# A change to a kernel

A Trainium2 kernel in raw Bass. Each change is traced through the code before it is run; then its result is given, and at the end why.

## The inputs

From the reference program:

~~~python
D_MODEL = 2048
BATCH = 1
SEQ = 256
DEPTH = 1
MLA_HEADS = D_MODEL // 128
Q_LORA = 512
KV_LORA = 512
NOPE_DIM = 128
ROPE_DIM = 64
V_DIM = 128
ROPE_THETA = 10000.0
Q_BLOCK = 128
MASK_VALUE = -1e30
HGRN_HEADS = D_MODEL // 128
HGRN_DK = 128
HGRN_DV = 128
HGRN_K = HGRN_HEADS * HGRN_DK
HGRN_V = HGRN_HEADS * HGRN_DV
CHUNK = 64
MIN_FORGET = 1e-30
D_FF = ((8 * D_MODEL // 3 + 255) // 256) * 256
CONV_WIDTH = 3
EPS = 1e-6
IN_SPLITS = (Q_LORA, KV_LORA, ROPE_DIM, HGRN_K, HGRN_K, HGRN_V, HGRN_V, D_MODEL, D_MODEL)
IN_WIDTH = sum(IN_SPLITS)
kernel_name = "hybrid_mla_hgrn2_convffn_trunk"
_drawn_inputs = setup_inputs
def setup_inputs(seed: int = 0) -> dict:
    key = jax.random.key(seed)
    ks = jax.random.split(key, 24)
    f32 = jnp.float32
    def nrm(k, shape, scale):
        return jax.random.normal(k, shape, f32) * scale
    def gain(k, shape):
        return 1.0 + 0.02 * jax.random.normal(k, shape, f32)
    res_scale = (2.0 * DEPTH) ** -0.5
    x = jax.random.normal(ks[0], (BATCH, SEQ, D_MODEL), f32)
    offsets = jax.random.randint(ks[1], (BATCH, 1), 0, 4096, dtype=jnp.int32)
    positions = offsets + jnp.arange(SEQ, dtype=jnp.int32)[None, :]
    return {
        "x": x,
        "positions": positions,
        "attn_norm_g": gain(ks[2], (DEPTH, D_MODEL)),
        "w_in": nrm(ks[3], (DEPTH, D_MODEL, IN_WIDTH), D_MODEL ** -0.5),
        "q_norm_g": gain(ks[4], (DEPTH, Q_LORA)),
        "w_uq": nrm(ks[5], (DEPTH, Q_LORA, MLA_HEADS * (NOPE_DIM + ROPE_DIM)), Q_LORA ** -0.5),
        "kv_norm_g": gain(ks[6], (DEPTH, KV_LORA)),
        "w_ukv": nrm(ks[7], (DEPTH, KV_LORA, MLA_HEADS * (NOPE_DIM + V_DIM)), KV_LORA ** -0.5),
        "hgrn_lb_logits": nrm(ks[8], (DEPTH, HGRN_K), 0.5),
        "hgrn_out_norm_g": gain(ks[9], (DEPTH, HGRN_DV)),
        "w_branch_a": nrm(ks[10], (DEPTH, MLA_HEADS * V_DIM, D_MODEL), (MLA_HEADS * V_DIM) ** -0.5),
        "w_branch_b": nrm(ks[11], (DEPTH, HGRN_V, D_MODEL), HGRN_V ** -0.5),
        "w_out": nrm(ks[12], (DEPTH, D_MODEL, D_MODEL), D_MODEL ** -0.5 * res_scale),
        "ffn_norm_g": gain(ks[13], (DEPTH, D_MODEL)),
        "w_up": nrm(ks[14], (DEPTH, D_MODEL, 2 * D_FF), D_MODEL ** -0.5),
        "conv_w": nrm(ks[15], (DEPTH, CONV_WIDTH, 2 * D_FF), CONV_WIDTH ** -0.5),
        "conv_b": nrm(ks[16], (DEPTH, 2 * D_FF), 0.01),
        "w_down": nrm(ks[17], (DEPTH, D_FF, D_MODEL), D_FF ** -0.5 * res_scale),
        "final_norm_g": gain(ks[18], (D_MODEL,)),
    }
def setup_inputs(seed=0):
    import zlib
    import numpy as np
    out = dict(_drawn_inputs(seed))
    spreads = {}
    factors = {'attn_norm_g': 7.205,
     'q_norm_g': 8.0,
     'kv_norm_g': 8.0,
     'hgrn_out_norm_g': 8.0,
     'ffn_norm_g': 18.154,
     'conv_b': 37.34,
     'final_norm_g': 8.095}
    for name, (base, spread) in spreads.items():
        noise = np.random.default_rng([zlib.crc32(name.encode()), seed]).standard_normal(out[name].shape)
        drawn = base * np.exp(spread * noise) if base else spread * noise
        out[name] = __import__('jax').numpy.asarray(drawn.astype(out[name].dtype))
    for name, factor in factors.items():
        out[name] = (out[name] * factor).astype(out[name].dtype)
    return out
~~~

## The kernel

This version passes the check below. Parts that the changes do not touch are left out, as marked.

~~~python
from contextlib import ExitStack
import numpy as np
import concourse.bass as bass
from concourse import mybir
F32 = mybir.dt.float32
F32R = mybir.dt.float32r
I32 = mybir.dt.int32
ALU = mybir.AluOpType
ACT = mybir.ActivationFunctionType
AX = mybir.AxisListType
P = 128
SEQ = 256
T = SEQ // P
D = 2048
# ... lines 15 to 19 left out
N = 512
EPS = 1e-6
MIN_FORGET = 1e-30
SCALE = float(NOPE + ROPE) ** -0.5
MASKED = -1e30
# ... lines 25 to 30 stand in the diff
GROUP_CHUNKS = KT // 2
FF_GROUPS = D_FF // 256
FF_KT = D_FF // P
UP_PAIRS = FF_GROUPS // 2
DOWN_CHUNKS = FF_KT // 2
# ... lines 36 to 40 left out
GROUP_GA = GROUP_Q0 + 4 * QUADS
GROUP_OUT = GROUP_GA + 8
G_ATTN, G_Q, G_KV, G_FFN, LOGITS, G_HGRN, CONV = 0, 16, 20, 24, 40, 56, 184
N_PARAMS = CONV + 4 * 4 * FF_GROUPS
C_IDENT, C_CAUSAL, C_SCAN, C_FREQ = 0, 128, 512, 1536
# ... lines 46 to 49 left out
    def plus(self, n):
        return Count(self.k + n, self.per, self.i, self.first)
# ... lines 52 to 63 left out
def wait(eng, sem, count):
    if count.least() <= 0:
        assert count.per == 0 or count.i is None, "a wait that may be void inside a loop"
        return
    eng.wait_ge(sem, count.value())
# ... lines 69 to 78 left out
def chunks(src, n, after=None, form="tokens", columns=N, nk=2):
# ... lines 80 to 84 left out
def hgrn_new(i):
    return {
        7: [("hf_out",)],
        17: [("hq_out", 2), ("forget", i)],
        19: [("log_forget",)],
        21: [("cumsum",)],
        23: [("hi_out",)],
# ... lines 92 to 100 stand in the diff
    table.setdefault(24, []).extend([("operand", "rec", 0, i), ("operand", "rec", 1, i)])
    return table
def merged(*tables):
    out = {}
    for table in tables:
        for k, steps in table.items():
            out.setdefault(k, []).extend(steps)
    return out
def pick(table, start, n=GROUP_CHUNKS):
    return {k - start: s for k, s in table.items() if start <= k < start + n}
# ... lines 111 to 119 stand in the diff
        if not old and g == 0:
            mine = merged({k: [("operand", "h", k + 2, 0)] for k in range(GROUP_CHUNKS - 2)}, mine)
            lags = {c: min(1, GROUP_CHUNKS - 1 - c) for c in range(GROUP_CHUNKS)}
            yield from with_lags(chunks("h", GROUP_CHUNKS, mine, form), lags)
        else:
            yield from chunks("h", GROUP_CHUNKS, mine, form)
# ... lines 126 to 130 left out
def branch_b_first():
    table = merged(hgrn_old(QUADS - 1), {
# ... lines 133 to 142 left out
    yield from chunks("rec", GROUP_CHUNKS, {
        0: [("kr_turn",)],
        2: [("kpe_turn",)],
        3: [("operand", "ckv", 0, 0), ("operand", "ckv", 1, 0)],
        7: [("branch_b", 0, 0, GROUP_GB)]}, "features")
    yield from chunks("rec", GROUP_CHUNKS, {7: [("branch_b", 1, 1, GROUP_GB + 1)]}, "features")
def branch_b_second():
    for g in range(2):
# ... lines 151 to 159 stand in the diff
def attention_section():
    for j in range(QUADS):
        s = 7 * j
        yield from chunks("cq", 2, {0: list(heads_at(s)), 1: [*heads_at(s + 1), ("q_out", j)]}, "features")
        yield from chunks("cq", 1, {0: [*heads_at(s + 2), ("q_rope", j)]}, columns=256, nk=4)
        yield from chunks("ckv", 2, {
# ... lines 166 to 170 left out
def branch_a(first):
    slot = 7 * QUADS
    for g in range(2):
        table = {k: list(heads_at(slot + g * GROUP_CHUNKS + k)) if first else [] for k in range(GROUP_CHUNKS)}
# ... lines 175 to 180 left out
    for g in range(2):
        j = g if first else 2 + g
        table = {7: [("branch_a", g, j, GROUP_GA + (0 if first else 4) + g)]}
# ... lines 184 to 186 left out
def out_section():
    yield ("merge", 3)
    for j in range(4):
        table = {7: [("x2_out", j)]}
# ... lines 191 to 194 left out
def up_first():
    table = {0: [("h2_norm",)], 1: [("operand", "h2", 6, 0)], 2: [("operand", "h2", 7, 0)],
# ... lines 197 to 204 left out
def down_section():
    last = FF_GROUPS - 1
    for j in range(4):
        table = {DOWN_CHUNKS - 1: [("y_out", j)]}
# ... lines 209 to 241 left out
def walk(eng, at, do):
    for make, first, end in SECTIONS:
        if first is None:
            for step in make(None):
                if step[0] in do:
                    do[step[0]](*step[1:])
                at.passed(step)
            continue
        rate = {}
        for step in make(0):
            for name in names_of(step):
                rate[name] = rate.get(name, 0) + 1
        if not any(step[0] in do for step in make(0)):
            for name, n in rate.items():
                at.done[name] = at.done.get(name, 0) + n * (end - first)
            continue
        before = dict(at.done)
        with eng.Fori(first, end) as i:
            at.rate, at.i, at.first = rate, i, first
            for step in make(i):
                if step[0] in do:
                    do[step[0]](*step[1:])
                at.passed(step)
        at.rate, at.i, at.first = {}, None, 0
        at.done = {n: before.get(n, 0) + rate.get(n, 0) * (end - first) for n in {*before, *rate}}
def build(nc, weights, x, params, consts, level_masks, positions, final_gain, out):
    with ExitStack() as ctx:
        def sem(name):
            return ctx.enter_context(nc.semaphore(name))
        arena_bytes = 212480
        base = -(-nc.sbuf_base // 32) * 32
        ctx.enter_context(nc.sbuf_tensor("arena", [P, arena_bytes // 4], F32))
# ... lines 274 to 285 left out
        merged, _ = place("merged", o, [4, T, N])
        tokens, o = place("tokens", o, [T, D])
        piece, o = place("piece", o, [2, N])
        par, o = place("par", o, [N_PARAMS])
        ident, o = place("ident", o, [P])
        factor_diag, _ = place("factor_diag", o, [T, P])
        causal, o = place("causal", o, [3 * P])
        factor_row, _ = place("factor_row", o, [SEQ])
        cos2, o = place("cos2", o, [T, ROPE])
        sin2, o = place("sin2", o, [T, ROPE])
        ones, _ = place("ones", o, [P])
        kpeT, o = place("kpeT", o, [SEQ])
        sq_sum, o = place("sq_sum", o, [T, 4])
        stat, o = place("stat", o, [T, 4])
        root, o = place("root", o, [T, 4])
        rstd, o = place("rstd", o, [T, 4])
# ... lines 302 to 313 left out
        forget, o = place("forget", o, [4, SEQ])
# ... lines 315 to 319 left out
        junk, _ = place("junk", o, [T, D])
# ... lines 321 to 324 left out
        scan_mask, o = place("scan_mask", o, [4, SEQ])
        lmask, o = place("lmask", o, [len(LEVELS), P], I32)
# ... lines 327 to 335 left out
        latent, _ = place("latent", rest, [T, N])
        gate_a, _ = place("gate_a", latents, [2, T, N])
        angle, o = place("angle", gate_b_at, [4, T, 32])
        freq, o = place("freq", o, [32])
        logit, o = place("logit", o, [4, HEADS])
        pos_i, _ = place("pos_i", o, [T], I32)
# ... lines 342 to 349 left out
        probs, o = place("probs", o, [2, 3 * P])
# ... lines 351 to 359 left out
        x2_squares, _ = place("x2_squares", shared, [T, N])
# ... lines 361 to 367 left out
        result, _ = place("result", o, [T, D])
        acc = ctx.enter_context(nc.psum_tensor("acc", [P, 2, T, N], F32))
        turn = ctx.enter_context(nc.psum_tensor("turn", [P, 2, N], F32))
        misc = ctx.enter_context(nc.psum_tensor("misc", [P, 2, N], F32))
        raw_in = [sem(f"raw_in{s}") for s in range(RING)]
        hi_made, lo_made, chunk_used = sem("hi_made"), sem("lo_made"), sem("chunk_used")
        acc_read = [sem("acc_read0"), sem("acc_read1")]
        turn_full, misc_full = sem("turn_full"), sem("misc_full")
        turn_read = [sem("turn_read0"), sem("turn_read1")]
        misc_read = [sem("misc_read0"), sem("misc_read1")]
        operand_hi, operand_lo = sem("operand_hi"), sem("operand_lo")
        x_in = [sem("x_in0"), sem("x_in1")]
        par_in, const_in, scan_in, lmask_in = sem("par_in"), sem("const_in"), sem("scan_in"), sem("lmask_in")
        causal_in, freq_in, pos_in = sem("causal_in"), sem("freq_in"), sem("pos_in")
        x_again_in, gain_in, stored = sem("x_again_in"), sem("gain_in"), sem("stored")
        squares, means, roots, normed0, normed1 = (
            sem("squares"), sem("means"), sem("roots"), sem("normed0"), sem("normed1"))
        inverses = sem("inverses")
        bounds_exp, bounds_done, sines = sem("bounds_exp"), sem("bounds_done"), sem("sines")
        forget_bounded, logs, cumsummed = sem("forget_bounded"), sem("logs"), sem("cumsummed")
        decay_diff, decay_exp, factors = sem("decay_diff"), sem("decay_exp"), sem("factors")
        gate_scaled, mix_squared, mix_mean, mix_root, rec_made = (
            sem("gate_scaled"), sem("mix_squared"), sem("mix_mean"), sem("mix_root"), sem("rec_made"))
        lat_squared, lat_mean, lat_root, lat_inverse = (
            sem("lat_squared"), sem("lat_mean"), sem("lat_root"), sem("lat_inverse"))
        rope_key, maxima, exps, inverted, probs_made, att_hi = (
            sem("rope_key"), sem("maxima"), sem("exps"), sem("inverted"), sem("probs_made"), sem("att_hi"))
        rope_query = sem("rope_query")
        diag_made, factors_out = sem("diag_made"), sem("factors_out")
        tap0, taps, silu_made, product, act_hi, act_lo = (
            sem("tap0"), sem("taps"), sem("silu_made"), sem("product"), sem("act_hi"), sem("act_lo"))
        pool_own = sem("pool_own")
# ... lines 400 to 406 stand in the diff
                    "act": (actT_hi, actT_lo)}
        targets = {"h": "h", "h2": "h", "rec": "rec", "cq": "cq", "ckv": "ckv"}
        rows_of = {"h": tokens, "h2": tokens, "rec": rec, "cq": latent, "ckv": latent}
# ... lines 410 to 415 left out
        def halves(ap, h):
            v = ap.rearrange("p a s -> p (a s)").rearrange("p (m two h) -> p m two h", two=2, h=h)
            return v[:, :, 0, :], v[:, :, 1, :]
# ... lines 419 to 434 stand in the diff
                    load(s, r * RING + s)
            for n in range(N_CHUNKS // RING * RING, N_CHUNKS):
                sp.wait_ge(lo_made, n + 1 - RING)
                load(n % RING, n)
            for part in range(2):
                for t in range(T):
                    sp.wait_ge(result_ready[t], part + 1)
                    cols = slice(part * (D // 2), (part + 1) * (D // 2))
                    sp.dma_start(out[t * P:(t + 1) * P, cols], result[:, t, cols]).then_inc(stored, 16)
            sp.wait_ge(stored, 16 * 2 * T)
        @block.tensor
        def _(pe):
            at = At()
            p_bank = {}
            def chunk(src, k0, nk, columns, lag, form, first, last):
# ... lines 450 to 455 left out
                if first:
                    wait(pe, acc_read[b], g.over(2))
                    if src == "att":
                        for m in range(2):
                            wait(pe, misc_read[m], at["misc"].plus(1 - m).over(2).plus(1))
                if lag is not None:
# ... lines 462 to 465 left out
                    else:
                        wait(pe, operand_lo, at["operand"].plus(-lag))
                for k in range(nk if form == "features" else 0):
                    for c in range(0, columns, P):
                        width = min(P, columns - c)
                        half, at_col = c // (2 * P), c % (2 * P) // P * SEQ
                        to = acc[0:width, b, half, at_col:at_col + SEQ]
# ... lines 473 to 478 left out
                for k in range(nk if form == "tokens" else 0):
                    for t in range(T):
                        x_h = hi[:, k0 + k, t * P:(t + 1) * P]
                        x_l = lo[:, k0 + k, t * P:(t + 1) * P]
                        to = acc[:, b, t, 0:columns]
# ... lines 484 to 492 left out
            def turns(b, pieces):
                for q, (src, rows) in enumerate(pieces):
                    ins = pe.transpose(turn[0:rows, b, q * P:(q + 1) * P], src, ident[:])
                ins.then_inc(turn_full, 1)
# ... lines 497 to 505 stand in the diff
                    pe.wait_ge(acc_read[g % 2], g // 2 + 1)
                elif kind == "rec":
                    wait(pe, rec_made, at["mix_norm"])
# ... lines 509 to 523 left out
                pe.wait_ge(rope_key, 1)
                turns(b, [(kpe_tok[:, t, :], P) for t in range(T)])
            def level(n, p):
                m = at["misc"]
# ... lines 528 to 534 stand in the diff
                    wait(pe, acc_read[g.mod(2)], g.over(2).plus(1))
                for a in range(2):
                    head = 2 * p + a
                    if h == 2 * CHUNK:
                        ins = pe.matmul(misc[:, b, a * P:(a + 1) * P], f[:, head, 0:P], f[:, head, P:2 * P],
                                        start=True, stop=True)
                        continue
                    for t in range(T):
                        cols, q = slice(t * P, (t + 1) * P), 2 * a + t
# ... lines 544 to 550 left out
                ins.then_inc(misc_full, 1)
            def mix(t):
# ... lines 553 to 557 left out
                for h in range(4):
                    to = misc[:, b, h * P:(h + 1) * P]
                    cols = slice(h * P, (h + 1) * P)
# ... lines 561 to 572 left out
            def scores(h):
# ... lines 574 to 582 left out
                for t in range(T):
                    to = misc[:, b, 0:P] if t == 0 else misc[:, b, P:3 * P]
# ... lines 585 to 589 left out
            def p_turn(h):
# ... lines 591 to 594 left out
            def pv(h):
# ... lines 596 to 600 left out
                cols = slice(a * P, (a + 1) * P)
# ... lines 602 to 605 left out
            def row_scale():
                b = at["misc"].mod(2)
                wait(pe, misc_read[b], at["misc"].over(2).plus(1))
# ... lines 609 to 611 left out
                ins.then_inc(misc_full, 1)
            walk(pe, at, dict(chunk=chunk, operand=operand, kr_turn=kr_turn, kpe_turn=kpe_turn,
                              level=level, mix=mix, qp_turn=qp_turn, scores=scores, p_turn=p_turn, pv=pv,
                              row_scale=row_scale))
        @block.scalar
        def _(act):
# ... lines 618 to 630 left out
            def split():
                n = at["split"]
                slot = n.mod(RING)
                wait(act, raw_in[slot], n.over(RING).plus(1).times(16))
# ... lines 635 to 651 stand in the diff
                hi = operands[targets[kind]][0]
                kt = bass.ds(i * 4 + 2 * p, 2) if kind == "rec" else slice(2 * p, 2 * p + 2)
                wait(act, turn_read[b], u.over(2).plus(1))
                act.activation(hi[:, kt, :].rearrange("p k s -> p (k s)"), piece[:, s.mod(2), :],
                               ACT.Copy).then_inc(operand_hi, 1)
            def tables_step():
                act.wait_ge(bounds_exp, 2)
                act.activation(sin2[:, :, 0:32], angle[:, 2], ACT.Sin, scale=-1.0)
                act.activation(sin2[:, :, 32:64], angle[:, 2], ACT.Sin)
                act.activation(cos2[:, :, 0:32], angle[:, 3], ACT.Sin)
                act.activation(cos2[:, :, 32:64], angle[:, 3], ACT.Sin).then_inc(sines, 1)
            def bounds():
                act.wait_ge(bounds_exp, 3)
                act.activation(logit[:, 1, :], logit[:, 0, :], ACT.Exp).then_inc(bounds_done, 1)
            def hf_out():
                from_acc(heads_rows(forget[:]), ACT.Sigmoid)
            def hq_out(since):
                from_acc(heads_rows(qq[:]), ACT.Silu, [(misc_full, at["misc"])], since)
            def log_forget():
                wait(act, forget_bounded, at["forget"])
                act.activation(fac[:, 0], fac[:, 0], ACT.Ln)
                act.activation(fac[:, 1], fac[:, 1], ACT.Ln, scale=SPAN).then_inc(logs, 1)
            def hi_out():
                from_acc(hv[:], ACT.Copy)
            def hg_out():
                from_acc(hgate[:], ACT.Silu, [(rec_made, at["mix_norm"])])
            def decay(n):
                wait(act, decay_diff, at["decay"].plus(1))
                act.activation(fac[:, n % 2], fac[:, n % 2], ACT.Exp).then_inc(decay_exp, 1)
            def mix(t):
                m = at["misc"]
                wait(act, misc_full, m.plus(1))
                act.activation(square[:, t, :], misc[:, m.mod(2), :], ACT.Square).then_inc(mix_squared, 1)
            def mix_norm():
                wait(act, mix_mean, at["mix_norm"].plus(1))
                act.activation(root[:], means4[:], ACT.Sqrt).then_inc(mix_root, 1)
# ... lines 688 to 692 left out
            def latent_step(w):
# ... lines 694 to 704 left out
                act.activation(latent[:, 1, :], acc[:, b, 1, :], ACT.Copy,
                               scale=rstd[:, 1, 1:2]).then_inc(acc_read[b], 1)
# ... lines 707 to 720 left out
            def scores(h):
# ... lines 722 to 727 left out
            def p_turn(h):
                from_turn(probsT[:, h % 2, :], ACT.Copy, 3 * P)
            def pv(h):
                m = at["misc"]
                wait(act, misc_full, m.plus(1))
                act.activation(attT_hi[:, h, :], misc[:, m.mod(2), 0:SEQ], ACT.Copy).then_inc(att_hi, 1)
# ... lines 734 to 737 left out
            def merge(j):
                wait(act, chunk_used, at["chunk"].plus(-2))
                wait(act, merged_made, Count(j + 1))
                act.activation(merged_hi[:, 4 * j:4 * j + 4, :], merged[:, j].rearrange("p t (h s) -> p (t h) s", s=SEQ),
                               ACT.Copy).then_inc(merged_his, 1)
            def squares_of(junk_rows, j):
                g = at["group"].k - 1
                act.wait_ge(acc_read[g % 2], g // 2 + 1)
                for t in range(T):
                    act.activation(junk_rows[:, t, :], tokens[:, t, j * N:(j + 1) * N], ACT.Square,
                                   accum_out=sq_sum[:, t, j:j + 1]).then_inc(squares, 1)
            def x2_squares_of(j):
                squares_of(x2_squares, j)
# ... lines 751 to 757 stand in the diff
                wait(act, product, at["ff_gate"])
                for p in range(2):
                    for f in range(2):
                        taps_at = conv_taps(i, g, p, f)
                        ins = act.activation(yconv[:, p, f, :], uT[:, 2 * p + f, :], ACT.Identity,
                                             scale=par[:, bass.ds(taps_at + 2, 1)],
                                             bias=par[:, bass.ds(taps_at + 3, 1)])
                ins.then_inc(tap0, 1)
            def ff_gate(i, g):
# ... lines 767 to 769 left out
                act.activation(actT_hi[:, bass.ds(i * 4 + 2 * g, 2), :].rearrange("p k s -> p (k s)"), prod[:],
                               ACT.Copy).then_inc(act_hi, 1)
            def load_final_gain():
# ... lines 773 to 791 stand in the diff
                               q_out=q_out, k_out=k_out, v_out=v_out, qp_turn=qp_turn, merge=merge,
                               scores=scores, p_turn=p_turn, pv=pv, reload_x=reload_x, x2_out=x2_squares_of,
                               h2_norm=h2_norm, conv=conv, ff_gate=ff_gate, y_out=y_squares_of,
                               load_final_gain=load_final_gain, final=final))
        @block.vector
        def _(dve):
# ... lines 798 to 802 left out
            def split():
                n = at["split"]
                slot = n.mod(RING)
                wait(dve, hi_made, n.plus(1))
                dve.tensor_tensor(w_lo[:, slot, :], raw[:, slot, :], f32(w_hi[:, slot, :]),
# ... lines 808 to 832 stand in the diff
            def row_scale():
                m = at["misc"]
                wait(dve, misc_full, m.plus(1))
                dve.tensor_copy(factor_row[:], misc[:, m.mod(2), 0:SEQ]).then_inc(factors_out, 1)
            def up_out():
                b, _ = acc_here()
# ... lines 839 to 847 left out
            def operand(kind, p, i):
# ... lines 849 to 854 left out
                if kind in gains:
                    g0 = gains[kind] + 2 * p
                    dve.wait_ge(par_in, 16)
                    dve.tensor_tensor(piece[:, s.mod(2), :].rearrange("p (k s) -> p k s", k=2),
                                      turn[:, b, :].rearrange("p (k s) -> p k s", k=2),
                                      par[:, g0:g0 + 2].unsqueeze(2).to_broadcast([P, 2, SEQ]),
                                      ALU.mult).then_inc(turn_read[b], 1)
# ... lines 862 to 866 left out
            def tables_step():
# ... lines 868 to 878 left out
                dve.wait_ge(pos_in, 16)
                dve.wait_ge(freq_in, 16)
# ... lines 881 to 884 left out
                own(dve.tensor_scalar(angle[:, 1], angle[:, 0], 1.0 / two_pi, rounder, ALU.mult, ALU.add))
                own(dve.tensor_scalar(angle[:, 1], angle[:, 1], -rounder, None, ALU.add))
                for c in (c1, c2, c3):
                    own(dve.scalar_tensor_tensor(out=angle[:, 0], in0=angle[:, 1], scalar=-c, in1=angle[:, 0],
                                                 op0=ALU.mult, op1=ALU.add))
                own(dve.tensor_scalar(angle[:, 2], angle[:, 0], top, -top, ALU.min, ALU.max))
                own(dve.scalar_tensor_tensor(out=angle[:, 1], in0=angle[:, 2], scalar=-1.0, in1=angle[:, 2],
                                             op0=ALU.mult, op1=ALU.max))
                dve.tensor_scalar(angle[:, 3], angle[:, 1], -1.0, float(np.pi / 2), ALU.mult,
                                  ALU.add).then_inc(bounds_exp, 2)
            def bounds():
                dve.wait_ge(par_in, 16)
                logits = par[:, LOGITS:LOGITS + HEADS]
                dve.tensor_tensor(logit[:, 0, :], logits, logits, ALU.subtract).then_inc(bounds_exp, 1)
                dve.wait_ge(bounds_done, 1)
                dve.reciprocal(logit[:, 2, :], logit[:, 1, :]).then_inc(bounds_done, 1)
                dve.wait_ge(bounds_done, 2)
                dve.tensor_tensor(logit[:, 3, :], logit[:, 1, :], logit[:, 2, :], ALU.mult).then_inc(bounds_done, 1)
                dve.wait_ge(bounds_done, 3)
                dve.tensor_tensor(bound[:, 0, :], logit[:, 3, :], logit[:, 3, :], ALU.subtract).then_inc(bounds_done, 1)
                dve.wait_ge(bounds_done, 4)
                dve.tensor_scalar(bound[:, 1, :], bound[:, 0, :], -1.0, 1.0, ALU.mult, ALU.add).then_inc(bounds_done, 1)
            def forget_step(i):
                g = at["group"].plus(-2)
                wait(dve, acc_read[g.mod(2)], g.over(2).plus(1))
                wait(dve, misc_full, at["misc"])
                dve.wait_ge(bounds_done, 5)
# ... lines 912 to 916 left out
                wait(dve, forget_own, at["forget"].plus(1))
                dve.tensor_scalar(fac[:, 0], forget[:], 1.0 / SPAN, None, ALU.max)
                dve.tensor_scalar(fac[:, 1], forget[:], MIN_FORGET, 1.0 / SPAN, ALU.max, ALU.min)
                dve.tensor_scalar(kk[:], forget[:], -1.0, 1.0, ALU.mult, ALU.add).then_inc(forget_bounded, 1)
            def cumsum():
                wait(dve, logs, at["log_forget"])
                dve.wait_ge(scan_in, 16)
                dve.tensor_tensor(fac[:, 0], fac[:, 0], fac[:, 1], ALU.add).then_inc(cumsum_own, 1)
                wait(dve, cumsum_own, at["cumsum"].plus(1))
# ... lines 926 to 933 stand in the diff
                dve.tensor_tensor(f_lo, f_lo, k_lo, ALU.mult)
                dve.tensor_tensor(f_up, f_up, q_up, ALU.mult).then_inc(factors, 1)
            def level(n, p):
                m = at["misc"]
                b = m.mod(2)
                wait(dve, misc_full, m.plus(1))
# ... lines 940 to 945 left out
                else:
                    dve.memset(spare[:, 2 * n + p:2 * n + p + 1], 0.0)
                    dve.wait_ge(lmask_in, 16)
# ... lines 949 to 953 left out
            def mix(t):
                wait(dve, mix_squared, at["mix"].plus(1))
                dve.tensor_reduce(stat[:, t, :], square[:, t, :].rearrange("p (h v) -> p h v", h=4), AX.X,
                                  ALU.add).then_inc(mix_own, 1)
            def mix_norm():
                wait(dve, mix_own, at["mix"])
                dve.tensor_scalar(means4[:], stat[:], 1.0 / P, EPS, ALU.mult, ALU.add).then_inc(mix_mean, 1)
                wait(dve, mix_root, at["mix_norm"].plus(1))
                dve.reciprocal(rstd[:], root[:]).then_inc(mix_own2, 1)
                wait(dve, mix_own2, at["mix_norm"].plus(1))
                m0 = at["misc"].plus(-2)
                for t in range(T):
                    b = m0.plus(t).mod(2)
                    dve.tensor_tensor(rec[:, t, :].rearrange("p (h v) -> p h v", h=4),
                                      misc[:, b, :].rearrange("p (h v) -> p h v", h=4),
                                      rstd[:, t, :].unsqueeze(2).to_broadcast([P, 4, P]),
                                      ALU.mult).then_inc(misc_read[b], 1)
# ... lines 971 to 977 stand in the diff
                mean(sq_sum[:, :, w], LORA, lat_mean, to=1)
                dve.wait_ge(lat_root, w + 1)
                dve.reciprocal(rstd[:, :, 1], root[:, :, 1]).then_inc(lat_inverse, 1)
# ... lines 981 to 990 left out
            def kr_turn():
                b, u = banks(at)
                wait(dve, turn_full, u.plus(1))
                dve.wait_ge(sines, 1)
# ... lines 995 to 1010 left out
            def branch_b(g, j, gate_group):
                b, _ = acc_here()
# ... lines 1013 to 1021 left out
            def scores(h):
# ... lines 1023 to 1032 left out
            def probs_step(h):
                dve.wait_ge(exps, h + 1)
                dve.reciprocal(row_inv[:, h % 2, :], row_sum[:, h % 2, :]).then_inc(inverted, 1)
            def pv(h):
# ... lines 1037 to 1041 left out
            def x2_out(j):
                b, _ = acc_here()
                dve.wait_ge(x_again_in, 16)
                cols = slice(j * N, (j + 1) * N)
                dve.tensor_tensor(tokens[:, :, cols], acc[:, b], x_again[:, :, cols], ALU.add).then_inc(acc_read[b], 1)
            def y_out(j):
                b, _ = acc_here()
                cols = slice(j * N, (j + 1) * N)
                dve.tensor_tensor(tokens[:, :, cols], acc[:, b], tokens[:, :, cols], ALU.add).then_inc(acc_read[b], 1)
                if j == 3:
# ... lines 1052 to 1054 left out
                    dve.tensor_tensor(result[:, :, cols], tokens[:, :, cols],
                                      gain_row[:, cols].unsqueeze(1).to_broadcast([P, T, N]), ALU.mult
                                      ).then_inc(gained, 1)
# ... lines 1058 to 1069 left out
            def ff_gate(i, g):
                wait(dve, silu_made, at["ff_gate"].plus(1))
                dve.tensor_tensor(prod[:], silu_g[:], yconv[:, 1].rearrange("p f s -> p (f s)"),
                                  ALU.mult).then_inc(product, 1)
                wait(dve, act_hi, at["ff_gate"].plus(1))
                kt = bass.ds(i * 4 + 2 * g, 2)
                dve.tensor_tensor(actT_lo[:, kt, :].rearrange("p k s -> p (k s)"), prod[:],
# ... lines 1077 to 1092 stand in the diff
                               final=final))
# ... lines 1094 to 1110 stand in the diff
                    end = b4[:, :, :, CHUNK - 1:CHUNK]
                    pool.tensor_tensor(sums01[:].unsqueeze(2), end[:, :, 0, :], end[:, :, 1, :],
                                       ALU.add).then_inc(pool_own, 1)
                    pool.tensor_tensor(f4[:, :, 1, :], end[:, :, 1, :].to_broadcast([P, 4, CHUNK]), b4[:, :, 1, :],
                                       ALU.subtract)
                    pool.tensor_copy(f4[:, :, 2, :], b4[:, :, 2, :])
                    pool.tensor_tensor(f4[:, :, 3, :], b4[:, :, 3, :], end[:, :, 2, :].to_broadcast([P, 4, CHUNK]),
                                       ALU.add)
                    wait(pool, pool_own, at["cumsum"])
                    pool.tensor_tensor(f4[:, :, 0, :], sums01[:].unsqueeze(2).to_broadcast([P, 4, CHUNK]),
                                       b4[:, :, 0, :], ALU.subtract).then_inc(decay_diff, 1)
                    return
                f_lo, f_up = halves(f, h)
                b_lo, b_up = halves(bb[:], h)
                blocks = 4 * SEQ // (2 * h)
                end = b_lo[:, :, h - 1:h].to_broadcast([P, blocks, h])
                pool.tensor_tensor(f_lo, end, b_lo, ALU.subtract)
                (pool.tensor_copy(f_up, b_up) if h == CHUNK else
                 pool.tensor_tensor(f_up, b_up, end, ALU.subtract)).then_inc(decay_diff, 1)
            def probs_step(h):
# ... lines 1131 to 1133 left out
                pool.tensor_scalar(probs[:, r, P:3 * P], probs[:, r, P:3 * P], row_inv[:, r, 1:2], None,
                                   ALU.mult).then_inc(probs_made, 1)
            def y_out(j):
                if j < 3:
                    g = at["group"].k - 1
                    cols = slice(j * N, (j + 1) * N)
                    pool.wait_ge(acc_read[g % 2], g // 2 + 1)
                    pool.wait_ge(gain_in, 16)
# ... lines 1142 to 1148 stand in the diff
    c = np.zeros((P, N_CONST), np.float32)
    c[:, C_IDENT:C_IDENT + P] = np.eye(P)
    triangle = np.where(np.arange(P)[None, :] <= np.arange(P)[:, None], 0.0, MASKED)
    c[:, C_CAUSAL:C_CAUSAL + P] = triangle
    c[:, C_CAUSAL + 2 * P:C_CAUSAL + 3 * P] = triangle
    c[:, C_SCAN:C_SCAN + 4 * SEQ] = (np.arange(4 * SEQ) % CHUNK != 0)
# ... lines 1155 to 1163 left out
def kernel(**inputs):
# ... lines 1165 to 1217 left out
    params = np.concatenate([along_partitions(a[k][0]) for k in ("attn_norm_g", "q_norm_g", "kv_norm_g", "ffn_norm_g",
# ... lines 1219 to 1238 left out
~~~

## The check

Each version is built for the chip and then run in the instruction-level simulator with its race detector on. The run must end, and the outputs must be finite and agree with the reference within bounds. A version can fail by a data race, a semaphore race, a deadlock, NaN or inf, wrong values, a read of memory that it has not written, or a refusal by the build. The simulator fills memory that was never written with NaN and refuses most reads of bytes that still belong to an earlier tile.

## Change 1, to the kernel above

~~~diff
--- before.py
+++ after.py
@@ -25,6 +25,7 @@
 CHUNK = 64
 LEVELS = (128, 64, 32, 16, 8, 4, 2, 1, 0)
 SPAN = float(2.0 ** 60)
+X_SHARE = D * 5 // 8
 RING = 4
 CH = 2 * N
 QUADS = HEADS // 4
@@ -92,9 +93,12 @@
         31: [("hg_out",)],
     }
 def hgrn_old(i):
-    table = {1: [("level", 8, 0), ("level", 8, 1)]}
+    table = {0: [("diff", 0)], 1: [("level", 8, 0), ("level", 8, 1)], 4: [("gate_scale",)]}
     for n in range(len(LEVELS) - 1):
+        if n:
+            table.setdefault(2 * n - 1, []).append(("diff", n))
         table.setdefault(2 * n, []).append(("decay", n))
+        table.setdefault(2 * n + 1, []).append(("factors", n))
         table.setdefault(2 * n + 2, []).extend([("level", n, 0), ("level", n, 1)])
     table.setdefault(18, []).extend([("mix", 0), ("mix", 1)])
     table.setdefault(20, []).append(("mix_norm",))
@@ -111,9 +115,9 @@
 def hgrn_section(i, old):
     table = merged(hgrn_old(i - 1), hgrn_new(i)) if old else hgrn_new(i)
     if not old:
-        yield from [("x_norm",), ("operand", "h", 0, 0), ("operand", "h", 1, 0)]
-        yield from (("split",) for _ in range(RING))
-        table = merged(table, {5: [("tables",)], 6: [("bounds",)]})
+        yield from [("x_norm",), ("x_rows", 0), ("split",), ("operand", "h", 0, 0), ("x_rows", 1), ("operand", "h", 1, 0),
+                    ("split",), ("x_rows", 2), ("x_rows", 3), ("split",), ("split",)]
+        table = merged(table, {6: [("bounds",)], 26: [("tables",)]})
     for g in range(4):
         mine = pick(table, g * GROUP_CHUNKS)
         form = "features" if g < 2 else "tokens"
@@ -151,9 +155,9 @@
         yield from chunks("h", GROUP_CHUNKS, {7: [("gate_out", g, "b")]}, "features")
     for g in range(2):
         yield from chunks("rec", GROUP_CHUNKS, {7: [("branch_b", g, 2 + g, GROUP_GB + 7 + g)]}, "features")
-FIRST_HEAD = 8
+FIRST_HEAD = 7
 def heads_at(slot):
-    for back, name in ((4, "pv"), (2, "p_turn"), (1, "probs"), (0, "scores")):
+    for back, name in ((5, "pv"), (3, "p_turn"), (1, "probs"), (0, "scores")):
         h = slot - back - FIRST_HEAD
         if h >= 0 and h % 2 == 0 and h // 2 < HEADS:
             yield (name, h // 2)
@@ -400,7 +404,7 @@
         sum_own, table_own, forget_own, cumsum_own, mix_own, mix_own2 = (
             sem("sum_own"), sem("table_own"), sem("forget_own"), sem("cumsum_own"), sem("mix_own"), sem("mix_own2"))
         merged_made, merged_his, merged_los = sem("merged_made"), sem("merged_his"), sem("merged_los")
-        gained = sem("gained")
+        gained, warm, x_own = sem("gained"), sem("warm"), sem("x_own")
         result_ready = [sem("result_ready0"), sem("result_ready1")]
         operands = {"h": (hT_hi, hT_lo), "rec": (recT_hi, recT_lo), "cq": (cqT_hi, cqT_lo),
                     "ckv": (ckvT_hi, ckvT_lo), "att": (attT_hi, attT_lo), "merged": (merged_hi, merged_lo),
@@ -419,16 +423,22 @@
         block = ctx.enter_context(nc.Block())
         @block.sync
         def _(sp):
-            for t in range(T):
-                sp.dma_start(tokens[:, t, :], x[t * P:(t + 1) * P, :]).then_inc(x_in[t], 16)
-                if t == 0:
-                    sp.dma_start(ident[:], consts[:, C_IDENT:C_IDENT + P]).then_inc(const_in, 16)
-            sp.dma_start(par[:], params).then_inc(par_in, 16)
             def load(slot, n):
                 sp.dma_start(raw[:, slot, :], weights[bass.ds(n, 1), :, :].rearrange("a p c -> p (a c)")
                              ).then_inc(raw_in[slot], 16)
-            for s in range(RING):
+            for t in range(T):
+                sp.dma_start(tokens[:, t, :], x[t * P:(t + 1) * P, :]).then_inc(x_in[t], 16)
+            sp.dma_start(ident[:], consts[:, C_IDENT:C_IDENT + P]).then_inc(const_in, 16)
+            load(0, 0)
+            sp.dma_start(par[:], params).then_inc(par_in, 16)
+            for s in range(1, RING):
                 load(s, s)
+            sp.dma_start(scan_mask[:], consts[:, C_SCAN:C_SCAN + 4 * SEQ].rearrange("p (h s) -> p h s", h=4)
+                         ).then_inc(scan_in, 16)
+            sp.dma_start(lmask[:], level_masks).then_inc(lmask_in, 16)
+            sp.dma_start(freq[:], consts[:, C_FREQ:C_FREQ + 32]).then_inc(freq_in, 16)
+            sp.dma_start(pos_i[:], positions).then_inc(pos_in, 16)
+            sp.dma_start(causal[:], consts[:, C_CAUSAL:C_CAUSAL + 3 * P]).then_inc(causal_in, 16)
             with sp.Fori(1, N_CHUNKS // RING) as r:
                 for s in range(RING):
                     sp.wait_ge(lo_made, r * RING + (s + 1 - RING))
@@ -497,9 +507,9 @@
             def operand(kind, p, i):
                 b = turn_bank()
                 if kind == "h":
+                    pe.wait_ge(normed0, p // 2 + 1)
+                    pe.wait_ge(normed1, p // 2 + 1)
                     if p == 0:
-                        pe.wait_ge(normed0, 1)
-                        pe.wait_ge(normed1, 1)
                         pe.wait_ge(const_in, 16)
                 elif kind == "h2":
                     g = GROUP_OUT + p // 2
@@ -528,7 +538,7 @@
                 b, h, f = m.mod(2), LEVELS[n], fac[:, n % 2]
                 wait(pe, misc_read[b], m.over(2).plus(1))
                 if h:
-                    wait(pe, factors, at["decay"])
+                    wait(pe, factors, at["factors"])
                 else:
                     wait(pe, forget_bounded, at["forget"])
                     g = at["group"].plus(-3)
@@ -635,17 +645,20 @@
                 wait(act, chunk_used, n.plus(1 - RING))
                 act.activation(w_hi[:, slot, :], raw[:, slot, :], ACT.Copy).then_inc(hi_made, 1)
             def x_norm():
-                for t in range(T):
+                for t, width in ((0, D), (1, X_SHARE)):
                     act.wait_ge(x_in[t], 16)
-                    act.activation(junk[:, t, :], tokens[:, t, :], ACT.Square,
+                    act.activation(junk[:, t, 0:width], tokens[:, t, 0:width], ACT.Square,
                                    accum_out=sq_sum[:, t, 0:1]).then_inc(squares, 1)
-                normalise(0, tokens)
-            def normalise(which, to):
+                norm_root(0)
+            def x_rows(c):
+                cols = slice(c * N, (c + 1) * N)
+                if c == 0:
+                    act.wait_ge(inverses, 1)
+                act.activation(tokens[:, 0, cols], tokens[:, 0, cols], ACT.Copy, scale=rstd[:, 0, 0:1]
+                               ).then_inc(normed0, 1)
+            def norm_root(which):
                 act.wait_ge(means, which + 1)
                 act.activation(root[:, :, 0], stat[:, :, 0], ACT.Sqrt).then_inc(roots, 1)
-                act.wait_ge(inverses, which + 1)
-                if to is not None:
-                    act.activation(to[:, 0, :], tokens[:, 0, :], ACT.Copy, scale=rstd[:, 0, 0:1]).then_inc(normed0, 1)
             def operand(kind, p, i):
                 b, u = banks(at)
                 s = at["operand"]
@@ -751,7 +764,7 @@
             def y_squares_of(j):
                 squares_of(uT[:].rearrange("p (t h) s -> p t (h s)", t=T), j)
             def h2_norm():
-                normalise(1, None)
+                norm_root(1)
             def conv(i, g):
                 n = at["group"].plus(-1)
                 wait(act, acc_read[n.mod(2)], n.over(2).plus(1))
@@ -773,19 +786,16 @@
                 wait(act, chunk_used, at["chunk"])
                 act.dma_start(gain_row[:], final_gain).then_inc(gain_in, 16)
             def final():
-                normalise(2, None)
+                norm_root(2)
+                act.wait_ge(inverses, 3)
                 act.wait_ge(gained, 4)
                 for part in range(2):
                     cols = slice(part * (D // 2), (part + 1) * (D // 2))
                     act.activation(result[:, 0, cols], result[:, 0, cols], ACT.Copy,
                                    scale=rstd[:, 0, 0:1]).then_inc(result_ready[0], 1)
-            act.dma_start(freq[:], consts[:, C_FREQ:C_FREQ + 32]).then_inc(freq_in, 16)
-            act.dma_start(pos_i[:], positions).then_inc(pos_in, 16)
-            act.dma_start(scan_mask[:], consts[:, C_SCAN:C_SCAN + 4 * SEQ].rearrange("p (h s) -> p h s", h=4)
-                          ).then_inc(scan_in, 16)
-            act.dma_start(causal[:], consts[:, C_CAUSAL:C_CAUSAL + 3 * P]).then_inc(causal_in, 16)
-            act.dma_start(lmask[:], level_masks).then_inc(lmask_in, 16)
-            walk(act, at, dict(split=split, x_norm=x_norm, operand=operand, tables=tables_step, bounds=bounds,
+            act.wait_ge(warm, 1)
+            act.activation(root[:, 0, 0:1], root[:, 0, 1:2], ACT.Sqrt)
+            walk(act, at, dict(split=split, x_norm=x_norm, x_rows=x_rows, operand=operand, tables=tables_step, bounds=bounds,
                                hf_out=hf_out, hq_out=hq_out,
                                log_forget=log_forget, hi_out=hi_out, hg_out=hg_out, decay=decay, mix=mix,
                                mix_norm=mix_norm, gate_out=gate_out, latent=latent_step, key_out=key_out, kpe_turn=kpe_turn,
@@ -808,25 +818,35 @@
                                   ALU.subtract).then_inc(lo_made, 1)
             def mean(columns, width, count_sem, to=0):
                 dve.tensor_scalar(stat[:, :, to], columns, 1.0 / width, EPS, ALU.mult, ALU.add).then_inc(count_sem, 1)
-            def normalise(which, to):
+            def norm_inverse(which):
                 dve.wait_ge(roots, which + 1)
                 dve.reciprocal(rstd[:, :, 0], root[:, :, 0]).then_inc(inverses, 1)
                 dve.wait_ge(inverses, which + 1)
-                if to is not None:
-                    dve.tensor_scalar(to[:, 1, :], tokens[:, 1, :], rstd[:, 1, 0:1], None, ALU.mult).then_inc(normed1, 1)
             def x_norm():
+                dve.wait_ge(x_in[1], 16)
+                dve.scalar_tensor_tensor(out=junk[:, 1, X_SHARE:D], in0=tokens[:, 1, X_SHARE:D], scalar=1.0,
+                                         in1=tokens[:, 1, X_SHARE:D], op0=ALU.mult, op1=ALU.mult).then_inc(x_own, 1)
+                dve.wait_ge(x_own, 1)
+                dve.tensor_reduce(sq_sum[:, 1, 1:2], junk[:, 1, X_SHARE:D], AX.X, ALU.add).then_inc(x_own, 1)
                 dve.wait_ge(squares, 2)
+                dve.wait_ge(x_own, 2)
+                dve.tensor_tensor(sq_sum[:, 1, 0:1], sq_sum[:, 1, 0:1], sq_sum[:, 1, 1:2], ALU.add).then_inc(x_own, 1)
+                dve.wait_ge(x_own, 3)
                 mean(sq_sum[:, :, 0], D, means)
-                normalise(0, tokens)
-            def summed_norm(which, to):
+                norm_inverse(0)
+            def x_rows(c):
+                cols = slice(c * N, (c + 1) * N)
+                dve.tensor_scalar(tokens[:, 1, cols], tokens[:, 1, cols], rstd[:, 1, 0:1], None,
+                                  ALU.mult).then_inc(normed1, 1)
+            def summed_norm(which):
                 dve.wait_ge(squares, 2 + 2 * 4 * which)
                 dve.tensor_reduce(stat[:, :, 2], sq_sum[:], AX.X, ALU.add).then_inc(sum_own, 1)
                 dve.wait_ge(sum_own, which)
                 mean(stat[:, :, 2], D, means)
-                normalise(which, to)
+                norm_inverse(which)
             def h2_norm():
                 dve.memset(ones[:], 1.0)
-                summed_norm(1, None)
+                summed_norm(1)
                 for t in range(T):
                     ins = dve.tensor_scalar(factor_diag[:, t, :], ident[:], rstd[:, t, 0:1], None, ALU.mult)
                 ins.then_inc(diag_made, 1)
@@ -926,8 +946,8 @@
                 dve.tensor_tensor_scan(bb[:].rearrange("p h s -> p (h s)"), scan_mask[:].rearrange("p h s -> p (h s)"),
                                        fac[:, 0].rearrange("p h s -> p (h s)"), 0.0, ALU.mult,
                                        ALU.add).then_inc(cumsummed, 1)
-            def decay(n):
-                wait(dve, decay_exp, at["decay"].plus(1))
+            def factors_step(n):
+                wait(dve, decay_exp, at["factors"].plus(1))
                 f_lo, f_up = halves(fac[:, n % 2], LEVELS[n])
                 k_lo, _ = halves(kk[:], LEVELS[n])
                 _, q_up = halves(qq[:], LEVELS[n])
@@ -971,7 +991,7 @@
                 for t in range(T):
                     c = m0.plus(t)
                     wait(dve, misc_read[c.mod(2)], c.over(2).plus(2))
-                wait(dve, gate_scaled, at["hg_out"])
+                wait(dve, gate_scaled, at["gate_scale"])
                 dve.tensor_tensor(rec[:], rec[:], hgate[:], ALU.mult).then_inc(rec_made, 1)
             def latent_step(w):
                 dve.wait_ge(lat_squared, 2 * (w + 1))
@@ -1077,16 +1097,17 @@
                                   f32(actT_hi[:, kt, :].rearrange("p k s -> p (k s)")),
                                   ALU.subtract).then_inc(act_lo, 1)
             def final():
-                summed_norm(2, None)
+                summed_norm(2)
                 dve.wait_ge(gained, 4)
                 for part in range(2):
                     cols = slice(part * (D // 2), (part + 1) * (D // 2))
                     dve.tensor_scalar(result[:, 1, cols], result[:, 1, cols], rstd[:, 1, 0:1], None,
                                       ALU.mult).then_inc(result_ready[1], 1)
+            dve.memset(root[:], 1.0).then_inc(warm, 1)
             dve.memset(scores_T[:, 0:2], 0.0).then_inc(misc_read[0], 1)
             dve.memset(scores_T[:, 2:4], 0.0).then_inc(misc_read[1], 1)
-            walk(dve, at, dict(split=split, x_norm=x_norm, operand=operand, tables=tables_step, bounds=bounds,
-                               forget=forget_step, cumsum=cumsum, decay=decay, level=level, mix=mix,
+            walk(dve, at, dict(split=split, x_norm=x_norm, x_rows=x_rows, operand=operand, tables=tables_step, bounds=bounds,
+                               forget=forget_step, cumsum=cumsum, factors=factors_step, level=level, mix=mix,
                                mix_norm=mix_norm, latent=latent_step, kr_turn=kr_turn, q_rope=q_rope,
                                branch_b=branch_b, branch_a=branch_a, scores=scores, probs=probs_step, pv=pv,
                                merge=merge, x2_out=x2_out, h2_norm=h2_norm, row_scale=row_scale, up_out=up_out, conv=conv, ff_gate=ff_gate, y_out=y_out,
@@ -1094,17 +1115,18 @@
         @block.gpsimd
         def _(pool):
             at = At()
-            def hg_out():
+            def gate_scale():
                 g = at["group"].plus(-1)
                 wait(pool, acc_read[g.mod(2)], g.over(2).plus(1))
+                pool.wait_ge(par_in, 16)
                 v = hgate[:].rearrange("p t (h v) -> p (t h) v", h=4)
                 pool.tensor_tensor(v, v, par[:, G_HGRN:G_HGRN + P].unsqueeze(1).to_broadcast([P, 4 * T, P]),
                                    ALU.mult).then_inc(gate_scaled, 1)
-            def decay(n):
+            def diff(n):
                 h, f = LEVELS[n], fac[:, n % 2]
                 wait(pool, cumsummed, at["cumsum"])
                 if n >= 2:
-                    wait(pool, misc_full, at["misc"].plus(-2))
+                    wait(pool, misc_full, at["misc"])
                 if h == 2 * CHUNK:
                     b4 = bb[:].rearrange("p h (c s) -> p h c s", s=CHUNK)
                     f4 = f.rearrange("p h (c s) -> p h c s", s=CHUNK)
@@ -1142,7 +1164,7 @@
                     pool.tensor_tensor(result[:, :, cols], tokens[:, :, cols],
                                        gain_row[:, cols].unsqueeze(1).to_broadcast([P, T, N]), ALU.mult
                                        ).then_inc(gained, 1)
-            walk(pool, at, dict(hg_out=hg_out, decay=decay, probs=probs_step, y_out=y_out))
+            walk(pool, at, dict(gate_scale=gate_scale, diff=diff, probs=probs_step, y_out=y_out))
 def conv_taps(i, g, p, f):
     return i * (2 * 16) + (CONV + 16 * g + 8 * p + 4 * f)
 def shape_constants():
~~~

### Trace

1. The hunks, in diff order.
 - `X_SHARE = D * 5 // 8` is 1280.
 - `hgrn_old` splits each level into `diff`, `decay` and `factors`, and moves the gate to `gate_scale` at chunk 4.
 - `hgrn_section` adds `x_rows` steps, interleaves splits, and changes `{5: tables, 6: bounds}` to `{6: bounds, 26: tables}`.
 - `FIRST_HEAD` goes from 8 to 7, with `pv` and `p_turn` one slot further back.
 - Semaphores `warm` and `x_own` are new.
 - Sync takes over the constant DMAs; `load(0, 0)` now precedes `par`.
 - The TensorE `operand` waits on `normed0/normed1` per `p // 2 + 1`; `level` waits on `at["factors"]`.
 - ScalarE: `x_norm`, `x_rows`, `norm_root`; `final` gains a wait on `inverses`; DMAs leave its queue; a warm-up Sqrt is added.
 - VectorE: a share of the squares, `norm_inverse`, `x_rows`, `factors_step`, a count on `gate_scale`, and a `root` memset.
 - GpSimd: `gate_scale` and `diff`.

2. Levels. Does `diff(n)` overwrite `fac[:, n % 2]` while level n-2 still reads it?
 - By hand: diff 0 at chunk 0, diff 1 at 1, diff 2 at 3, diff 7 at 13. Level n is at 2n+2.
 - For n = 2, chunk 3 comes after level 8 (chunk 1) and level 0 (chunk 2). `wait(pool, misc_full, at["misc"])` therefore covers level 0.
 - For n = 7, level 5 at chunk 12 is covered. The dropped `plus(-2)` fits, because level n-1 is not yet counted at chunk 2n-1.
 - TensorE at level n sees `at["factors"]` including factors n (chunk 2n+1) and not n+1 (chunk 2n+3). The count matches.

3. First levels. For n = 0 and 1 no `misc_full` wait exists. `wait(pool, cumsummed, at["cumsum"])` follows the scan, the last reader of `fac[:, 0]`, and the earlier add that read `fac[:, 1]`. The preceding `forget` step waited for `misc_full` after level 7. Ordered.

4. `gate_scale`. At chunk 17 `forget` names the first group as `group - 2`, so the count is of completed groups. At `hg_out` (chunk 31) `group - 1` names group 3 of the section, and at chunk 4 of the next section no further group has ended, so it names the same one. `mix_norm` at chunk 20 waits `gate_scaled` at `at["gate_scale"]`, one per section, passed at chunk 4. `pool.wait_ge(par_in, 16)` covers the read of `par`.

5. Opening norm on VectorE.
 - The product into `junk[:, 1, 1280:2048]` increments `x_own` to 1, the reduce to 2, the add to 3, each waited for before its reader. `squares` at 2 covers the two accumulators from ScalarE.
 - Does VectorE write `tokens[:, 1, ...]` while ScalarE squares columns 0 to 1279? `dve.wait_ge(squares, 2)` comes before `x_rows`.
 - The later sums keep their counts: 2, then 10, then 18 for `squares`.

6. Rows against transposes. Operand p reads two 128-column tiles, so p = 0, 1 lie in `x_rows` 0 and p = 6, 7 in `x_rows` 3. The waits `p // 2 + 1` give 1, 1, 2, 2, 3, 3, 4, 4, and `normed0` and `normed1` each reach 4. Covered.

7. Removed wait. ScalarE no longer waits `inverses` at 2 in `h2_norm`. Its next write of `root[:, :, 0]` is `norm_root(2)`, after `means` reaches 3. VectorE increments that after its own `inverses` wait for norm 1. The removal is safe for `root`.

8. Warm-up. `dve.memset(root[:], 1.0).then_inc(warm, 1)` writes the bytes that the Sqrt reads behind `act.wait_ge(warm, 1)`. No unwritten read arises here.

9. `tables` and `bounds` now run in the opposite order: does anything count on the old order? They share `bounds_exp`.
 - VectorE tables end with `.then_inc(bounds_exp, 2)`; VectorE `bounds` does `.then_inc(bounds_exp, 1)`.
 - ScalarE tables do `act.wait_ge(bounds_exp, 2)`; ScalarE `bounds` does `act.wait_ge(bounds_exp, 3)`.
 - Old order: tables bring 2, `bounds` brings 3, and both waits pass.
 - New order: `pick(table, 0)` delivers `bounds` in group 0 at chunk 6; `pick(table, 24)` delivers `tables` in group 3 at index 2. Both engines walk one step list, so each meets `bounds` first.

10. Run by hand at chunk 6.
 - VectorE: `par_in` is met; the subtract writes `logit[:, 0, :]`, and `bounds_exp` becomes 1. Then `dve.wait_ge(bounds_done, 1)`.
 - ScalarE: `act.wait_ge(bounds_exp, 3)` finds 1. Its Exp, which supplies the first `bounds_done` increment, cannot issue.
 - The missing 2 come from VectorE's tables at chunk 26, behind its own wait for `bounds_done` at 1.

11. Can another increment break the cycle? The other printed increments of `bounds_done` all follow VectorE's stuck wait. The only other printed increment of `bounds_exp` is in `tables_step`. No diff hunk edits either `bounds` or either `tables_step`, so 3 and 2 stand. The omitted VectorE table lines belong to a step that has not been reached. The Trainium skill's page on hangs lists an unsatisfiable set of waits as a kernel-level cause; this is such a set.

12. Remaining places.
 - Sync start: the loads and constant DMAs have no waits between them, so `par_in` does arrive and chunk 6 is reached.
 - Constant destinations: do they now collide with `junk`? They were formerly issued from ScalarE's queue ahead of its squares with no wait for completion; their bytes and receivers are unchanged, and the receivers still wait `scan_in`, `lmask_in`, `freq_in`, `pos_in`. The exact layout after `junk` is not printed.
 - Attention slots: first score at slot 7, its `p_turn` at 10, its `pv` at 12; head 15 ends at slot 42. Some wait lines there are omitted, and that section lies after the stop.

13. Weighing. The cycle between ScalarE and VectorE in section 0 is certain on every schedule, since each engine executes `bounds` before `tables`. The accesses before it (opening norm, operands, splits) are ordered by the lines quoted above. The forecast is a deadlock in the first hidden-state section, at `bounds`, whether found at build or in simulation.

Verdict before the run: it deadlocks (chance of passing: 2 in 100).

### Result

The version deadlocked.

~~~text
DeadlockException: Deadlock detected!
simulate(): machine quiescent with 60 timeline(s) still parked — deadlock:
  core 0 I-10798: parked on SemWait { wait: SyncWait { sync_type: semaphore, id: 136, ant_name: Some("bounds_done"), wait_mode: sem_ge_imm, wait_value: Some(1), wait_reg: None }, receive_overhead_ns: 7 }
  core 0 I-12654: parked on SemWait { wait: SyncWait { sync_type: semaphore, id: 140, ant_name: Some("cumsummed"), wait_mode: sem_ge_reg, wait_value: None, wait_reg: Some("Pool_Pool_walk_fori_12648_i_snap_12651") }, receive_overhead_ns: 35 }
[cut]
~~~

## Trying a fix

Steps 9 to 11 already found this fault: the parked `bounds_done` wait for 1 is VectorE's in `bounds`; the Pool's `cumsummed` wait follows from it. The message is cut. A repair must make ScalarE's two `bounds_exp` thresholds follow the new order: 1 for `bounds`, 3 for tables.

~~~diff
--- before.py
+++ after.py
@@ -669,5 +669,5 @@
                                ACT.Copy).then_inc(operand_hi, 1)
             def tables_step():
-                act.wait_ge(bounds_exp, 2)
+                act.wait_ge(bounds_exp, 3)
                 act.activation(sin2[:, :, 0:32], angle[:, 2], ACT.Sin, scale=-1.0)
                 act.activation(sin2[:, :, 32:64], angle[:, 2], ACT.Sin)
@@ -675,5 +675,5 @@
                 act.activation(cos2[:, :, 32:64], angle[:, 3], ACT.Sin).then_inc(sines, 1)
             def bounds():
-                act.wait_ge(bounds_exp, 3)
+                act.wait_ge(bounds_exp, 1)
                 act.activation(logit[:, 1, :], logit[:, 0, :], ACT.Exp).then_inc(bounds_done, 1)
             def hf_out():
~~~

The subtract brings `bounds_exp` to 1 and releases the Exp; the tables' later 2 bring it to 3 and release the sines. That later increment follows VectorE's wait for the Exp, so it cannot race with the wait for 1. Remaining risk lies behind the old stop: `freq` and `pos_i` are now read at chunk 26, and left-out attention lines meet new slots. The count-based waits printed there fit, so passing is likely. Chance of passing: 85 in 100.

The patched version passed the check.

The pass confirms that thresholds 1 and 3 cure the cycle; it was not run on a chip. No order is added, since `bounds` already precedes the tables on both engines, and nothing of the change is given up. "A repair must make ScalarE's two `bounds_exp` thresholds follow" is too strong: separate counters would also do. Of the two thresholds only that of `bounds` had to change: after the subtract, the tables' one increment of 2 takes the count from 1 to 3, so a wait for 2 there would pass on the same increment as a wait for 3. That `freq` and `pos_i` are read at chunk 26 rests on left-out lines; only their waits are printed.

## Why change 1 failed

The rule comes from the code: a shared counter's threshold can encode the order of its increments. Before the change, tables at chunk 5 and `bounds` at chunk 6 gave the counts in the order that the thresholds assumed, and that order alone protected these lines. A chip would hang too, since its engines synchronise through the same semaphores (not run).

The trace in hindsight. The forecast was right, and for the right cause; steps 9 to 11 decided it. The wait on `inverses` that `final` gains by step 1 was there before, inside `normalise(2, None)`; the hunk only moves it. Recounted, these hold: `X_SHARE` 1280, diff 7 at chunk 13, `normed0` up to 4, head 15's `pv` at slot 42. Step 12 rested partly on left-out lines for the attention waits and the layout after `junk`, and said so. The failing run stops before the attention section, while the constant DMAs and the writes of `junk` come before the stop. The patched version carries the same lines and passed in the simulator, which settles the doubts there and not on a chip.

To carry over. When a change reorders two steps whose increments go to one semaphore, recompute every threshold on that semaphore for the new order and check that no missing increment lies behind a wait that the stopped engine would have to satisfy.
